# A change to a kernel

A Trainium2 kernel in raw Bass. Each change is traced through the code before it is run; then its result is given, and at the end why.

## The inputs

From the reference program:

~~~python
D_MODEL = 1024
BATCH = 1
SEQ = 256
DEPTH = 2
N_HEADS = 16
HEAD_DIM = 64
N_KV_HEADS = 4
ROT_DIM = HEAD_DIM // 4
ROPE_THETA = 500000.0
MOBA_BLOCK = 256
MOBA_TOPK = 3
MOBA_QCHUNK = 32
WINDOW = 128
D_FF = 2816
CONV_W = 3
N_A = DEPTH // 2
N_B = DEPTH - N_A
EPS = 1e-6
NEG = -1e30
DEPTH_2 = 1
N_MIXERS = 4
CHUNK = 64
CONV_K = 5
PLE_DIM = 256
GDN_QK_HEADS = 8
GDN_V_HEADS = 16
GDN_HEAD_DIM = 128
GDN_KEY_WIDTH = GDN_QK_HEADS * GDN_HEAD_DIM
GDN_VAL_WIDTH = GDN_V_HEADS * GDN_HEAD_DIM
GDN_CONV_CH = 2 * GDN_KEY_WIDTH + GDN_VAL_WIDTH
GDN_IN = GDN_CONV_CH + GDN_VAL_WIDTH + 4 * GDN_V_HEADS
M2_D_INNER = 2 * D_MODEL
M2_HEAD_DIM = 64
M2_HEADS = M2_D_INNER // M2_HEAD_DIM
M2_GROUPS = 4
M2_HEADS_PER_GROUP = M2_HEADS // M2_GROUPS
M2_STATE = 128
M2_CONV_CH = M2_D_INNER + 2 * M2_GROUPS * M2_STATE
M2_IN = M2_D_INNER + M2_CONV_CH + 2 * M2_HEADS
HG_EXPAND = 128
HG_HEADS = D_MODEL // HG_EXPAND
HG_WIDTH = HG_HEADS * HG_EXPAND
HG_IN = 5 * HG_WIDTH
GLA_HEADS = 4
def setup_inputs(seed=0):
    out = dict(first_inputs(seed))
    for name, value in second_inputs(seed + 1).items():
        if name != "x":
            out[name + "_2"] = value
    return out
def setup_inputs(seed=0):
    import zlib
    import numpy as np
    out = dict(_drawn_inputs(seed))
    spreads = {}
    factors = {'attn_norm': 8.0,
     'kv_norm': 7.343,
     'sinks_b': 33.605,
     'ffn_norm': 3.127,
     'conv_b': 5.176,
     'gdn_norm_w_2': 16.321,
     'moe_b_group_2': 64.0,
     'moe_b_router_2': 21.67}
    for name, (base, spread) in spreads.items():
        noise = np.random.default_rng([zlib.crc32(name.encode()), seed]).standard_normal(out[name].shape)
        drawn = base * np.exp(spread * noise) if base else spread * noise
        out[name] = jnp.asarray(drawn.astype(out[name].dtype))
    for name, factor in factors.items():
        out[name] = (out[name] * factor).astype(out[name].dtype)
    return out
~~~

## The kernel

This version passes the check below. Parts that the changes do not touch are left out, as marked.

~~~python
from contextlib import ExitStack
import numpy as np
import concourse.bass as bass
from concourse import mybir
F32 = mybir.dt.float32
BF16 = mybir.dt.bfloat16
I32 = mybir.dt.int32
ALU = mybir.AluOpType
ACT = mybir.ActivationFunctionType
AX = mybir.AxisListType
P = 128
T = 256
# ... lines 13 to 19 left out
GH = 8
# ... lines 21 to 95 left out
def build(nc, a, consts, comb_dram, out):
    ctx = ExitStack()
    with ctx:
# ... lines 99 to 191 left out
        ktok = sb("ktok", [P, 2, TT, P])
# ... lines 193 to 235 left out
        acc = ctx.enter_context(nc.psum_tensor("acc", [P, 4, 512], F32))
# ... lines 237 to 314 left out
        gd = Stage("gdn", GH, 4, 1, {})
        gd.fronts = sem("gdn_projected")
        (gd.gates_in, gd.gates_added, gd.gates_exp, gd.gates_set, gd.gates_summed, gd.gates_ready) = (
            sem(f"gdn_gates_{n}") for n in ("projected", "added", "exp", "set", "summed", "ready"))
        gd.qk, gd.v, gd.z = sem("gdn_qk_projected"), sem("gdn_v_projected"), gd.fronts
        (gd.first, gd.taps, gd.tanh, gd.silu, gd.ztanh, gd.zsilu, gd.zready, gd.sq) = (
            sem(f"gdn_{n}") for n in ("first_tap", "taps", "tanh", "silu", "z_tanh", "z_silu", "z_ready", "squared"))
        (gd.ss, gd.vt, gd.row, gd.qkr, gd.kq, gd.vtok, gd.gu, gd.lgr, gd.expo, gd.decay) = (
            sem(f"gdn_{n}") for n in ("norms_summed", "v_transposed", "rows_summed", "norms_ready", "kq_ready",
                                      "vtok_ready", "gU_ready", "LG_ready", "exponent_ready", "decay_ready"))
        (gd.kk, gd.kt, gd.ktok, gd.db, gd.n1, gd.am, gd.y2, gd.x2t, gd.x2) = (
# ... lines 326 to 328 left out
        (gd.g, gd.gev, gd.xg, gd.xev, gd.yg, gd.yev) = (
            sem(f"gdn_{n}") for n in ("level_row", "level_row_ready", "level_product", "level_inverse_ready",
                                      "level_product_T", "level_inverse_T_ready"))
        (gd.r1, gd.vn1, gd.vdec, gd.s, gd.sev, gd.ks, gd.rb, gd.qse, gd.r2, gd.vn2, gd.o, gd.osum, gd.orms,
# ... lines 333 to 549 left out
        def _(pe):
# ... lines 551 to 710 left out
            def delta_rule():
# ... lines 712 to 743 left out
                                            w[:, k, tile % 2 * P:(tile % 2 + 1) * P], hT[:, k, :],
                                            start=k == 0, stop=k == KT - 1)
                        else:
                            t = tile - 4
                            ins = pe.matmul(wb[:, 2, t * T:(t + 1) * T], hT[:, k, t * P:(t + 1) * P],
                                            w_z(s)[:, k, :], start=k == 0, stop=k == KT - 1)
                    if q in (3, 7, 11):
                        ins.then_inc({3: gd.qk, 7: gd.v, 11: gd.z}[q], 1)
                def norms_and_sums(i):
                    pe.wait_ge(gd.sq, i + 1)
                    pe.matmul(wb[:, 3, :], ones, sq[:].rearrange("p a b -> p (a b)"), start=True, stop=True)\
                        .then_inc(gd.ss, 1)
                    pe.wait_ge(gd.silu, 4 * (i + 1))
                    for d in range(2):
                        pe.wait_ge(gd.gu, 2 * i + d + 1)
                        pe.matmul(wb[:, d, :], ones, gU[:, d].rearrange("p t v c -> p (t v c)"),
                                  start=True, stop=True).then_inc(gd.row, 1)
                def turn_values(i):
                    pe.wait_ge(gd.zsilu, i + 1)
                    for t, v in problems():
                        ins = pe.transpose(col(wb[:, 2, :], t, v), cq[:, 2 + v, t * P:(t + 1) * P], ident)
                    ins.then_inc(gd.vt, 1)
                def products(i, s):
                    pe.wait_ge(gd.kq, 2 * (i + 1))
                    for t in range(TT):
                        ins = pe.matmul(wb[:, 3, t * T:(t + 1) * T], kq[s][:, t, 0, :],
                                        kq[s][:, t].rearrange("p a b -> p (a b)"), start=True, stop=True)
                    ins.then_inc(gd.kk, 1)
                    pe.wait_ge(gd.vtok, i + 1)
                    for t in range(TT):
                        ins = pe.transpose(wb[:, 2, t * P:(t + 1) * P], kq[s][:, t, 0, :], ident)
                    ins.then_inc(gd.kt, 1)
                def first_inverse(i):
                    for d in range(2):
                        pe.wait_ge(gd.y2, 2 * i + d + 1)
                        for t, v in problems():
                            ins = pe.transpose(col(acc[:, 2 + d, :], t, v), YI[:, d, t, v, :], ident)
                        ins.then_inc(gd.x2t, 1)
                early = 5
                def turn_output(i):
                    pe.wait_ge(gd.on, i + 1)
                    for v in range(2):
                        for t in range(TT):
                            ins = pe.transpose(wb[:, 2, (2 * v + t) * P:(2 * v + t + 1) * P], og[:, t, v, :], ident)
                    ins.then_inc(gd.ot, 1)
                def body(i, s, more):
                    chunks = list(range(early, 12)) if more else []
                    further = not isinstance(i, int) or i < GH - 2
                    def fill(n):
                        for _ in range(n):
                            if chunks:
                                proj(i + 1, 1 - s, chunks.pop(0))
                    first_chunks = list(range(early)) if further else []
                    def fill_early(n):
                        for _ in range(n):
                            if first_chunks:
                                proj(i + 2, s, first_chunks.pop(0))
                    for n in range(len(LEVELS)):
                        for d in range(2):
                            if n == 0:
                                pe.wait_ge(gd.x2, 2 * i + d + 1)
                                if d == 0:
                                    pe.wait_ge(gd.ktok, i + 1)
                                    pe.wait_ge(gd.vtok, i + 1)
                            else:
                                pe.wait_ge(gd.xev, 10 * i + 2 * (n - 1) + d + 1)
                                pe.wait_ge(gd.yev, 12 * i + 2 * (n - 1) + d + 1)
                            for t, v in problems():
                                ins = pe.matmul(col(acc[:, d, :], t, v), AM[:, d, t, v, :], XI[:, d, t, v, :],
                                                start=True, stop=True)
                            ins.then_inc(gd.g, 1)
                        fill(1)
                        for d in range(2):
                            pe.wait_ge(gd.gev, 12 * i + 2 * n + d + 1)
                            if n < len(LEVELS) - 1:
                                for t, v in problems():
                                    ins = pe.matmul(col(acc[:, 2 + d, :], t, v), YI[:, d, t, v, :],
                                                    GI[:, d, t, v, :], start=True, stop=True)
                                ins.then_inc(gd.xg, 1)
                            for t, v in problems():
# ... lines 824 to 830 stand in the diff
                    if more:
                        norms_and_sums(i + 1)
                    pe.wait_ge(gd.yev, 12 * (i + 1))
                    for t, v in problems():
                        ins = pe.matmul(col(acc[:, 0, :], t, v), YI[:, t, t, v, :], vtok[s][:, t, v, :],
                                        start=True, stop=True)
                    ins.then_inc(gd.r1, 1)
                    if more:
                        turn_values(i + 1)
                    pe.wait_ge(gd.vdec, i + 1)
                    for t in range(TT):
                        ins = pe.matmul(acc[:, 1, t * T:(t + 1) * T], ktok[:, s, t, :],
                                        vdec[:, t].rearrange("p v c -> p (v c)"), start=True, stop=True)
                    ins.then_inc(gd.s, 1)
                    pe.wait_ge(gd.sev, i + 1)
                    for which in range(2):
                        for t in range(TT):
                            ins = pe.matmul(acc[:, 2 + which, t * T:(t + 1) * T], kq[s][:, t, which, :],
                                            Sst[:, 1 - t].rearrange("p v c -> p (v c)"), start=True, stop=True)
                        ins.then_inc(gd.ks, 1)
                    if more:
                        products(i + 1, 1 - s)
                        pe.wait_ge(gd.expo, 2 * (i + 2))
                    fill_early(1)
                    pe.wait_ge(gd.rb, i + 1)
                    for t, v in problems():
                        ins = pe.matmul(col(acc[:, 0, :], t, v), YI[:, 1 - t, t, v, :], rb[:, t, v, :],
                                        start=True, stop=True)
                    ins.then_inc(gd.r2, 1)
                    fill_early(1)
                    pe.wait_ge(gd.vn2, i + 1)
                    for t, v in problems():
                        pe.matmul(col(acc[:, 1, :], t, v), QA[:, t, t, v, :], vn1[:, t, v, :],
                                  start=True, stop=False)
                        ins = pe.matmul(col(acc[:, 1, :], t, v), QA[:, 1 - t, t, v, :], vn2[:, t, v, :],
                                        start=False, stop=True)
                    ins.then_inc(gd.o, 1)
# ... lines 868 to 875 stand in the diff
                norms_and_sums(0)
                turn_values(0)
                products(0, 0)
                first_inverse(0)
                for q in range(early):
                    proj(1, 1, q)
                in_pairs(pe, GH, body)
                pe.wait_ge(gd.OT, GH)
                pe.wait_ge(gd.osum, 2 * GH)
                for f in range(GV):
                    if f == GV - 2:
                        turn_output(GH - 1)
                        pe.wait_ge(gd.OT, GH + 1)
                    if f % 8 == 0:
                        pe.wait_ge(s_wout[f // 8], 16)
                    for t in range(TT):
                        for n in range(2):
                            ins = pe.matmul(all_acc[2 * t + n], OT[:, f, t * P:(t + 1) * P],
                                            w_out(f // 8)[:, f % 8, n * 512:(n + 1) * 512],
                                            start=f == 0, stop=f == GV - 1)
                        if f == GV - 1 and t == 0:
                            ins.then_inc(s_acc, 1)
                    if f % 8 == 7:
                        ins.then_inc(s_mixed, 1)
            def experts():
                hT_plain(1)
                for t in range(TT):
                    for k in range(KT):
                        ins = pe.matmul(acc[:, 0, t * 36:(t + 1) * 36], hT[:, k, t * P:(t + 1) * P], wr[:, k, :],
                                        start=k == 0, stop=k == KT - 1)
                ins.then_inc(rt_pe, 1)
            def route():
                pe.wait_ge(rt_dve, RT_COMB)
                for t in range(TT):
                    ins = pe.transpose(acc[0:EXPERTS, 1, t * P:(t + 1) * P],
                                       comb[:, t].rearrange("p g e -> p (g e)"), ident)
                pe.wait_ge(rt_dve, RT_CHOSEN)
                for t in range(TT):
                    for tile in range(t + 1):
                        pe.matmul(acc[:, 2, t * EXPERTS:(t + 1) * EXPERTS], const("le") if tile == t else ones,
                                  chosen[:, tile, :], start=tile == 0, stop=tile == t)
                for tile in range(TT):
                    ins = pe.matmul(acc[:, 2, TT * EXPERTS:(TT + 1) * EXPERTS], ones, chosen[:, tile, :],
                                    start=tile == 0, stop=tile == TT - 1)
                ins.then_inc(rt_pe, 1)
                pe.wait_ge(rt_dve, RT_PLACES)
                for t in range(TT):
                    ins = pe.transpose(acc[0:EXPERTS, 1, T + t * P:T + (t + 1) * P], place[:, t, :], ident)
                ins.then_inc(rt_pe, 1)
                pe.wait_ge(s_combT, 1)
                pe.wait_ge(s_most, 1)
            def routed():
                def gather(j, half):
                    for k in range(4 * half, 4 * half + 4):
                        for t in range(TT):
                            ins = pe.matmul(wb[:, half, (k % 4) * P:(k % 4 + 1) * P],
                                            xres[:, t, k * P:(k + 1) * P],
                                            sel_in[:, t].rearrange("p x c -> p (x c)"),
                                            start=t == 0, stop=t == TT - 1)
                    ins.then_inc(r_gath, 1)
                def body(j, s, more):
                    half = j // 2 if isinstance(j, int) else (j - s) // 2
                    pe.wait_ge(r_xa, j + 1)
                    pe.wait_ge(r_xd, j + 1)
                    pe.wait_ge(r_front[s], 64 * (half + 1))
                    for k in range(KT):
                        for x in range(2):
                            ins = pe.matmul(wb[x * CAP:(x + 1) * CAP, 2, :].rearrange("p (h c) -> p h c", h=2),
                                            xg[:, k, x * CAP:(x + 1) * CAP], w_both(s, x)[:, k],
                                            start=k == 0, stop=k == KT - 1)
                    ins.then_inc(r_up, 1)
                    if more:
                        pe.wait_ge(r_sel, j + 2)
                        gather(j + 1, 0)
                    pe.wait_ge(r_act, j + 1)
                    for f in range(2):
                        ins = pe.transpose(wb[:, 3, f * P:(f + 1) * P], aS[:, f * P:(f + 1) * P], ident)
                    ins.then_inc(r_turned, 1)
                    if more:
                        gather(j + 1, 1)
# ... lines 956 to 1017 left out
        def _(act):
# ... lines 1019 to 1102 left out
            def delta_rule():
# ... lines 1104 to 1128 left out
                def front(i, s, step):
# ... lines 1130 to 1135 left out
                    elif step == 1:
                        tanh(i, 0)
                    elif step == 2:
# ... lines 1139 to 1144 left out
                    elif step == 3:
                        tanh(i, 2)
                    elif step == 4:
# ... lines 1148 to 1167 left out
                def keys(i, s):
                    act.wait_ge(gd.kt, i + 1)
                    act.activation(ktok[:, s].rearrange("p t c -> p (t c)"), wb[:, 2, 0:T], ACT.Copy)\
                        .then_inc(gd.ktok, 1)
# ... lines 1172 to 1176 left out
                def body(i, s, more):
# ... lines 1178 to 1191 left out
                    act.wait_ge(gd.osum, 2 * (i + 1))
# ... lines 1193 to 1278 left out
        def _(dve):
# ... lines 1280 to 1407 left out
            def delta_rule():
# ... lines 1409 to 1448 left out
                def front(i, s, step):
# ... lines 1450 to 1452 left out
                    elif step == 1:
                        taps(i, 1)
                        silu(i, 0)
                    elif step == 2:
# ... lines 1457 to 1459 left out
                    elif step == 3:
                        taps(i, 3)
                        silu(i, 2)
                    elif step == 4:
# ... lines 1464 to 1491 left out
                def body(i, s, more):
# ... lines 1493 to 1534 left out
                    dve.tensor_tensor(og[:].rearrange("p t v c -> p (t v c)"), acc[:, 1, :],
                                      qse[:].rearrange("p t v c -> p (t v c)"), ALU.add).then_inc(gd.osum, 2)
# ... lines 1537 to 1800 left out
~~~

## The check

Each version is built for the chip and then run in the instruction-level simulator with its race detector on. The run must end, and the outputs must be finite and agree with the reference within bounds. A version can fail by a data race, a semaphore race, a deadlock, NaN or inf, wrong values, a read of memory that it has not written, or a refusal by the build. The simulator fills memory that was never written with NaN and refuses most reads of bytes that still belong to an earlier tile.

## Change 1, to the kernel above

~~~diff
--- before.py
+++ after.py
@@ -824,7 +824,9 @@
                                 ins = pe.matmul(col(acc[:, d, :], t, v), GI[:, d, t, v, :],
                                                 YI[:, d, t, v, :], start=True, stop=True)
                             ins.then_inc(gd.yg, 1)
-                        if n == 0:
+                        if n == 0 and not more:
+                            turn_output(i - 1)
+                        elif n == 0:
                             fill(1)
                         elif n == 4:
                             fill(12)
@@ -868,8 +870,9 @@
                     if more:
                         first_inverse(i + 1)
                         fill_early(early)
-                        pe.wait_ge(gd.ktok, i + 2)
-                        turn_output(i)
+                        if further:
+                            pe.wait_ge(gd.ktok, i + 2)
+                            turn_output(i)
                 for q in range(12):
                     proj(0, 0, q)
                 pe.wait_ge(gd.gates_ready, 1)
~~~

### Trace

1. The hunks.
   - Hunk 1, `body`, level n == 0: when `more` is false, `turn_output(i - 1)` is issued where `fill(1)` stood. It touches `gd.on`, `og`, `wb[:, 2, :]` and `gd.ot`.
   - Hunk 2, `body` tail: `pe.wait_ge(gd.ktok, i + 2)` and `turn_output(i)` now also need `further`.

2. Count of calls. `more` is false only on the last trip, since the tail calls `turn_output(GH - 1)` separately.
   - Before: i = 0..6 in the bodies, then 7 in the final loop, which is 8 calls.
   - After: `further` holds for i = 0..5, or for a symbolic i. Trip 6 skips. Trip 7 issues `turn_output(6)`. The final loop issues 7. That is again 8 calls, each index once and in order.
   - Could trip 6 run with a symbolic i, so that 6 is turned twice? The same `further` guards `proj(i + 2, ...)`. Symbolic at 6 would project head 8 of `GH = 8`, so the passing code relies on trip 6 being an integer. `in_pairs` itself is left out.

3. The fill that is displaced. With `more` false, `chunks` is `[]`, so `fill(1)` issued nothing at trip 7. The `elif n == 0` branch keeps `fill(1)` for trips 0..6. No projection chunk is lost.

4. The removed wait at trip 6 was `ktok >= 8`. It protected `wb[:, 2, 0:T]`, which holds the transposed keys of head 7 until ACT's `act.activation(ktok[:, s]..., wb[:, 2, 0:T], ACT.Copy)` has read them. The new site is in body(7), after n = 0, d = 0, where `pe.wait_ge(gd.ktok, i + 1)` is `ktok >= 8`. It is the same value, waited for before the first transpose. `vtok >= 8` is waited for there as well, so the older values of head 7 in bank 2 are consumed too. This overwrite is ordered.

5. Other traffic on bank `wb` 2 around the new site. Z projections, `turn_values` and `products` write it, and all belong to head i + 1, so trip 7 issues none. The next write is `turn_output(7)`, which comes after `pe.wait_ge(gd.OT, GH)`. At that point the copy of head 6 has to be out. The final `OT >= GH + 1` after the eighth call suggests one `OT` increment per body plus one. The calls before `OT >= 8` are still 0..6, so that count keeps its supply. The level products around the new call write `acc`, not `wb`.

6. Is `og` still head 6 when it is read? `turn_output(6)` waits `gd.on >= 7`, as before. DVE overwrites `og` in its body(7) with the sum over `acc[:, 1, :]`, the product signalled by `gd.o`. Its wait is left out. The PE issues the o products of head 7 after the moved transposes, and the Trainium skill's TensorE page states that MATMULs start and complete in program order. An increment of `gd.o` to 8 therefore implies that the transposes are done, as would a wait on `gd.ot >= 7`. Either form covers the overwrite.

7. Can `gd.on >= 7` block at the new place? The old code stood at that same wait at the end of trip 6, with fewer PE instructions issued. Whatever produces `on` for head 6 needed nothing from PE body(7). Waiting later cannot take that supply away.

8. The reverse direction: `ot = 7` now arrives later, behind `x2 >= 15` and `16`, `ktok`, `vtok`, and `gev >= 85` and `86` (12·7 + 1 and + 2). Does the engine that copies `wb` 2 into `OT` wait for `ot >= 7` before work that feeds these?
   - `ktok` and `vtok` of head 7 lie before the old transpose: `ktok >= 8` was required by it, and `vtok` precedes the key transposes in `products`. Neither could depend on `ot = 7`.
   - `x2` and `gev` at n = 0 could depend on it, if the copy stands ahead of the level 0 evacuation on its engine. The copy, the wait on `gd.ot` and the `gev` writers are in left-out lines, so no printed line shows a cycle or excludes one.
   - The PE does not wait for `xev` or `yev` of level 0 before the call, so a copy placed after the `gev` evacuation would be fed.

9. Legality. The transposes have the same operands and shapes as before. `i - 1` is the integer 6 and is used only in a semaphore value. `first_inverse(7)` ends trip 6 directly and writes `acc` 2 and 3. The level 0 matmuls that follow still wait `x2` before touching them.

10. Weighing. Data ordering, counts and bank reuse all close. The riskiest new access is the write of `wb[:, 2, :]` during trip 7, closed by `pe.wait_ge(gd.ktok, i + 1)`. The remaining risk is a deadlock through an `ot` wait placed ahead of the level 0 evacuations, which the printed lines do not show. The forecast is a pass.

Verdict before the run: it passes the check (chance of passing: 72 in 100).

### Result

The version failed with a data race.

~~~text
PsumBankConflict: PSUM bank conflict (core 0): PE WRITE(acc) and the earlier DVE READ(acc) both use PSUM bank 1, partitions 0-31, and nothing orders them: the earlier instruction is DVE instruction #1073 and engine PE is only synchronized with DVE instructions through #1072.
Prior Instruction I-6867 : DVE TensorTensor out=[dt.float32@work_set+10752:[[12416, 128], [1, 512]]] in=[dt.float32@acc_set+512:[[2048, 128], [1, 512]], dt.float32@work_set+10240:[[12416, 128], [1, 512]]] op=AluOpType.add  update:S[gdn_output_ready]+=2
Current Instruction I-2821 :  PE Matmult wait:S[gdn_first_inverse]>=16 out=[dt.float32@acc_set+512:[[2048, 128], [1, 128]]] in=[dt.float32@work_set+5632:[[12416, 128], [1, 128]], dt.float32@work_set+4608:[[12416, 128], [1, 128]]] start_tensor_calc=True stop_tensor_calc=True tile_size=(128, 128) tile_position=(0, 0) 
~~~

## Trying a fix

The message pairs DVE's `acc[:, 1, :]` read in the `ALU.add` into `og` (I-6867, `+=2`, the printed `gd.osum` line) with a PE matmul into bank 1 waiting `gdn_first_inverse` >= 16. With `2 * i + d + 1 = 16`, that is body(7), n = 0, d = 1, so the read is head 6's. Before the change, `turn_output(6)` ended trip 6 and its `gd.on >= 7` likely followed that add. The `if further:` hunk removes it; the moved call stands after the level 0 writes, and `x2 >= 16` reaches only DVE #1072. A repair must order the add before body(7) writes bank 1. `gd.osum >= 2 * (i + 1) = 14` at the end of trip 6 does so and leaves the transposes moved. Other trips keep `turn_output(i)`; the final loop already waits `osum`.

~~~diff
--- before.py
+++ after.py
@@ -874,4 +874,6 @@
                             pe.wait_ge(gd.ktok, i + 2)
                             turn_output(i)
+                        else:
+                            pe.wait_ge(gd.osum, 2 * (i + 1))
                 for q in range(12):
                     proj(0, 0, q)
~~~

At trip 6 the new wait asks for 14, which seven adds of 2 supply. The add needs `gd.o` of head 6, already issued, and older output turns, so the wait should not block. The final loop writes the accumulators after `osum >= 2 * GH` without first waiting for `on` of head 7, so the norm chain likely leaves `acc` alone. The remaining risk is the unprinted place of the `gd.ot` wait, which could still deadlock body(7). Chance of passing: 77 in 100.

The patched version passed the check.

The run confirms that `osum >= 14` after head 6 closes the race and that the moved call does not deadlock; the patched version was not run on a chip. The patch cures the fault. It also holds the d = 0 product, so a wait before d = 1 would do. The message does not show that "`x2 >= 16` reaches only DVE #1072": that number covers all PE waits up to the write, so `x2 >= 16` alone may reach less. That `on` follows the add, and the final loop's `acc` inference, rest on left-out lines.

## Why change 1 failed

The rule comes from the Trainium skill's PSUM page: a TensorE write and a VectorE read in one bank and quadrant at once raise `PSUM_COLLISION`, and the read can return wrong data. A semaphore must therefore order them.

Before the change, the `gd.on` wait inside `turn_output(6)` gave that order before trip 7. The lines that raise `gd.on` are left out, but of the two waits taken out of trip 6 it is the only one that trip 7 does not repeat before the bank 1 write. A chip is exposed too when the two accesses overlap, and also when the product lands before the add has read the bank, since the add then reads the new values (not run).

The trace in hindsight. Step 9 stopped short. It says that the level 0 matmuls "still wait `x2` before touching them", and it speaks only of `acc` 2 and 3. The first level 0 matmuls write `acc[:, d, :]`, banks 0 and 1, and no step asks who last read bank 1.

Step 6 named that reader, the sum over `acc[:, 1, :]`, but asked only about `og`. Step 7 treated `gd.on >= 7` as something that might block, and not as protection. Step 4 called `ktok >= 8` "the removed wait", though `gd.on >= 7` left trip 6 as well. Step 5 set the level products aside because they write `acc`, not `wb`. Step 10's "Data ordering, counts and bank reuse all close" was therefore false for ordering and bank reuse. It was also false that the riskiest new access was the write of `wb[:, 2, :]` and that the remaining risk was a deadlock.

The deadlock left open in step 8 did not appear: the patched version keeps the moved call and ran to its end.

To carry over. When a call that contains a wait is moved later on the PE queue, list every buffer and PSUM bank that the PE reads or writes between its old and new place, and find for each what orders that access after the earlier conflicting accesses of other engines. The wait may have protected a buffer or bank that the moved call itself never touches.
